# A change to a kernel

A Trainium2 kernel in Tile. Each change is traced through the code before it is run; then its result is given, and at the end why.

## The inputs

From the reference program:

~~~python
D_MODEL = 1024
BATCH = 1
SEQ = 2048
DEPTH = 2
N_A_LAYERS = DEPTH // 2
N_B_LAYERS = DEPTH - N_A_LAYERS
GLA_HEADS = 4
GLA_KEY_DIM = D_MODEL // 2
GLA_VAL_DIM = D_MODEL
GLA_HEAD_K = GLA_KEY_DIM // GLA_HEADS
GLA_HEAD_V = GLA_VAL_DIM // GLA_HEADS
GLA_GATE_RANK = 16
GLA_GATE_NORMALIZER = 16.0
GLA_CHUNK = 64
GLA_SPLITS = [GLA_KEY_DIM, 2 * GLA_KEY_DIM, 2 * GLA_KEY_DIM + GLA_VAL_DIM, 2 * GLA_KEY_DIM + 2 * GLA_VAL_DIM]
GLA_IN_DIM = 2 * GLA_KEY_DIM + 2 * GLA_VAL_DIM + GLA_GATE_RANK
SB_HEADS = 16
SB_HEAD_DIM = D_MODEL // SB_HEADS
SB_WIDTH = SB_HEADS * SB_HEAD_DIM
SB_QBLOCK = 128
RMS_EPS = 1e-6
kernel_name = 'yoco_gla_stickbreaking_adaln'
_first_inputs = setup_inputs
_narrow_inputs = setup_inputs
~~~

The reference program's inputs, by name, type and shape:

~~~text
x: float32 [1, 2048, 1024]
c: float32 [1, 1024]
norm_gain: float32 [2, 1024]
w_ada: float32 [2, 1024, 3072]
b_ada: float32 [2, 3072]
gla_w_in: float32 [1, 1024, 3088]
gla_w_gk2: float32 [1, 16, 512]
gla_b_gk: float32 [1, 512]
gla_o_gain: float32 [1, 256]
gla_w_out: float32 [1, 1024, 1024]
kv_gain: float32 [1024]
kv_w_ada: float32 [1024, 2048]
kv_b_ada: float32 [2048]
w_kv: float32 [1024, 2048]
sb_w_in: float32 [1, 1024, 2048]
sb_w_out: float32 [1, 1024, 1024]
final_gain: float32 [1024]
~~~

## The kernel

This version passes the check below.

~~~python
from contextlib import ExitStack
import numpy as np
import concourse.bass as bass
import concourse.tile as tile
from concourse import mybir
from concourse._compat import with_exitstack
F32 = mybir.dt.float32
F32R = mybir.dt.float32r
AF = mybir.ActivationFunctionType
ALU = mybir.AluOpType
PSUM = bass.MemoryType.PSUM
DRAM = bass.MemoryType.DRAM
P = 128
D = 1024
KT = D // P
SEQ = 2048
TG = 512
NG = SEQ // TG
GH = 4
GV = 256
SBP = 8
EPS = 1e-6
VECS = (("c", 8), ("b_ada", 48), ("norm_gain", 16), ("kv_b_ada", 16), ("kv_gain", 8),
        ("final_gain", 8), ("b_gk", 4), ("o_gain", 2))
GN = 16.0
QS = 128.0 ** -0.5
SCALE_B = 64.0 ** -0.5
@with_exitstack
def yoco_kernel(ctx: ExitStack, tc: tile.TileContext, I: dict, O: dict):
    nc = tc.nc
    cpool = ctx.enter_context(tc.tile_pool(name="cpool", bufs=1))
    act = ctx.enter_context(tc.tile_pool(name="act", bufs=12))
    wraw = ctx.enter_context(tc.tile_pool(name="wraw", bufs=3))
    wsp = ctx.enter_context(tc.tile_pool(name="wsp", bufs=10))
    m4 = ctx.enter_context(tc.tile_pool(name="m4", bufs=14))
    m2 = ctx.enter_context(tc.tile_pool(name="m2", bufs=22))
    pl = ctx.enter_context(tc.tile_pool(name="pl", bufs=4, space=PSUM))
    pz = ctx.enter_context(tc.tile_pool(name="pz", bufs=2, space=PSUM))
    pw = ctx.enter_context(tc.tile_pool(name="pw", bufs=2, space=PSUM))
    po = pl
    dram = ctx.enter_context(tc.tile_pool(name="dram", bufs=1, space=DRAM))
    def t2(name, dt=F32):
        return m2.tile([P, TG], dt, tag="m2", name=name)
    def t4(name, shape, dt=F32):
        return m4.tile(shape, dt, tag="m4", name=name)
    def tact(name):
        return act.tile([P, 2, TG], F32R, tag="act", name=name)
    def bank(pool, name):
        return pool.tile([P, 512], F32, tag=pool.name, name=name)
    ctx.enter_context(tc.manual_schedule(engines={mybir.EngineType.PE}))
    ident = cpool.tile([P, P], F32, tag="ident", name="ident")
    nc.gpsimd.memset(ident, 1.0)
    nc.gpsimd.affine_select(ident, ident, pattern=[[-1, P]], compare_op=ALU.is_equal,
                            fill=0.0, base=0, channel_multiplier=1)
    mean_d = cpool.tile([P, P], F32, tag="mean_d", name="mean_d")
    nc.vector.memset(mean_d, 1.0 / D)
    mean_v = cpool.tile([P, P], F32, tag="mean_v", name="mean_v")
    nc.vector.memset(mean_v, 1.0 / GV)
    ones = cpool.tile([P, 1], F32, tag="ones", name="ones")
    nc.vector.memset(ones, 1.0)
    epsc = cpool.tile([P, 1], F32, tag="epsc", name="epsc")
    nc.vector.memset(epsc, EPS)
    vecs = cpool.tile([P, sum(n for _, n in VECS)], F32, tag="vecs", name="vecs")
    nc.sync.dma_start(vecs, I["vecs"])
    off, V = 0, {}
    for name, n in VECS:
        V[name] = vecs[:, off:off + n]
        off += n
    c_col, b_ada, norm_gain = V["c"], V["b_ada"], V["norm_gain"]
    kv_b_ada, kv_gain, final_gain = V["kv_b_ada"], V["kv_gain"], V["final_gain"]
    b_gk, o_gain = V["b_gk"], V["o_gain"]
    s_col = cpool.tile([P, KT], F32, tag="s_col", name="s_col")
    nc.scalar.activation(s_col, c_col, AF.Sigmoid)
    nc.vector.tensor_tensor(s_col, s_col, c_col, op=ALU.mult)
    mods = {}
    def load_half(name, src, hf):
        raw = wraw.tile([P, 4, 256], F32, tag="wraw", name=f"wr_{name}_{hf}")
        nc.sync.dma_start(raw, src[:, 4 * hf:4 * hf + 4, :])
        hi = wsp.tile([P, 4, 256], F32R, tag="wsp", name=f"wh_{name}_{hf}")
        lo = wsp.tile([P, 4, 256], F32R, tag="wsp", name=f"wl_{name}_{hf}")
        return raw, hi, lo
    def load_split(name, src):
        out = []
        for hf in range(2):
            raw, hi, lo = load_half(name, src, hf)
            nc.scalar.activation(hi, raw, AF.Copy)
            nc.vector.tensor_tensor(lo, raw, hi.bitcast(F32), op=ALU.subtract)
            out += [(hi[:, j], lo[:, j]) for j in range(4)]
        return out
    def load_scaled(name, src, out, mod, acc):
        a, b = mod
        for hf in range(2):
            raw, hi, lo = load_half(name, src, hf)
            out += [(hi[:, j], lo[:, j]) for j in range(4)]
            for j in range(4):
                kt = 4 * hf + j
                s = a[:, kt:kt + 1]
                nc.scalar.activation(hi[:, j], raw[:, j], AF.Copy, scale=s)
                nc.vector.scalar_tensor_tensor(lo[:, j], raw[:, j], s, hi[:, j].bitcast(F32),
                                               op0=ALU.mult, op1=ALU.subtract)
                s = b[:, kt:kt + 1]
                if kt == 0:
                    nc.vector.tensor_scalar(acc, raw[:, j], s, None, op0=ALU.mult)
                else:
                    nc.vector.scalar_tensor_tensor(acc, raw[:, j], s, acc, op0=ALU.mult, op1=ALU.add)
                yield
    def mm3(out, w, blk, x, order=range(KT), first=True, last=True):
        end = len(order) - 1
        for i, kt in enumerate(order):
            hi, lo = w[kt]
            hi = hi[:, blk * P:(blk + 1) * P]
            lo = lo[:, blk * P:(blk + 1) * P]
            nc.tensor.matmul(out, hi, x[kt][0], start=first and i == 0, stop=False)
            nc.tensor.matmul(out, hi, x[kt][1], start=False, stop=False)
            nc.tensor.matmul(out, lo, x[kt][0], start=False, stop=last and i == end)
            yield
    def urgent():
        return tc.high_priority(offset=1000)
    def result(gen):
        while True:
            try:
                next(gen)
            except StopIteration as e:
                return e.value
    def run(gen):
        for _ in gen:
            pass
    def chain(*gens):
        for x in gens:
            yield from x
    def weave(main, *sides):
        for i, _ in enumerate(main):
            for gen, start, every in sides:
                if i >= start and (i - start) % every == 0:
                    next(gen, None)
    def sumsq_steps(name, xs):
        acc = t2(f"ss_{name}")
        for i, x in enumerate(xs):
            if i == 0:
                nc.scalar.activation(acc, x, AF.Square)
            else:
                s = t2(f"sq_{name}_{i}")
                nc.scalar.activation(s, x, AF.Square)
                nc.vector.tensor_tensor(acc, acc, s, op=ALU.add)
            yield
        return acc
    def rstd(name, sq, mean):
        ms = bank(po, f"ms_{name}")
        sq = sq if isinstance(sq, list) else [sq]
        for i, x in enumerate(sq):
            nc.tensor.matmul(ms, mean, x, start=i == 0, stop=i == len(sq) - 1)
        r = t2(f"r_{name}")
        q = t2(f"rq_{name}")
        nc.scalar.activation(r, ms, AF.Ln, bias=epsc)
        nc.scalar.activation(r, r, AF.Exp, scale=-0.5)
        nc.scalar.activation(q, r, AF.Square)
        nc.vector.scalar_tensor_tensor(q, ms, epsc, q, op0=ALU.add, op1=ALU.mult)
        nc.vector.tensor_scalar(q, q, -0.5, 1.5, op0=ALU.mult, op1=ALU.add)
        nc.vector.tensor_tensor(r, r, q, op=ALU.mult)
        return r
    def split(hi, lo, src):
        nc.scalar.activation(hi, src, AF.Copy)
        nc.vector.tensor_tensor(lo, src, hi.bitcast(F32), op=ALU.subtract)
        return hi, lo
    def ada_rows(name, w, j, pool):
        acc = t4(f"aa_{name}_{j}", [P, D])
        for kt in range(KT):
            raw = pool.tile([P, D], F32, tag=pool.name, name=f"wa_{name}_{j}_{kt}")
            nc.sync.dma_start(raw, w[kt * P:(kt + 1) * P, j * D:(j + 1) * D])
            s = s_col[:, kt:kt + 1]
            if kt == 0:
                nc.vector.tensor_scalar(acc, raw, s, None, op0=ALU.mult)
            else:
                nc.vector.scalar_tensor_tensor(acc, raw, s, acc, op0=ALU.mult, op1=ALU.add)
            yield
        return acc
    def ada_sum(pc, acc):
        for f in range(8):
            nc.tensor.matmul(pc[:, f:f + 1], acc[:, f * P:(f + 1) * P], ones, start=True, stop=True)
    def new_cond(name, n):
        mods[name] = cpool.tile([P, 8 * n], F32, tag=f"cond_{name}", name=f"cond_{name}")
        return mods[name]
    def ada(name, w, b, j0, n):
        cond = new_cond(name, n)
        for j in range(n):
            acc = yield from ada_rows(name, w, j0 + j, wraw)
            for _ in range(3):
                yield
            pc = bank(po, f"pc_{name}_{j}")
            ada_sum(pc, acc)
            nc.vector.tensor_tensor(cond[:, 8 * j:8 * j + 8], pc[:, 0:8],
                                    b[:, 8 * (j0 + j):8 * (j0 + j) + 8], op=ALU.add)
            yield
    def modulation(name, gain, cond):
        a = cpool.tile([P, KT], F32, tag=f"a_{name}", name=f"a_{name}")
        nc.vector.scalar_tensor_tensor(a, cond[:, 8:16], 1.0, gain, op0=ALU.add, op1=ALU.mult)
        return a, cond[:, 0:8]
    x1_d = [dram.tile([P, KT, TG], F32, tag=f"x1_{g}", name=f"x1_{g}") for g in range(NG)]
    xn_d = [dram.tile([P, KT, 2, TG], F32, tag=f"xn_{g}", name=f"xn_{g}") for g in range(NG)]
    og_d = [dram.tile([P, SBP, TG], F32, tag=f"og_{g}", name=f"og_{g}") for g in range(NG)]
    def load_x(g, i, name="x"):
        t = t4(f"{name}_{g}_{i}", [P, 2, TG])
        nc.sync.dma_start(t, I["x"][g][:, 2 * i:2 * i + 2, :])
        return [t[:, 0], t[:, 1]]
    def normed_in(T):
        r = rstd(f"x{T.g}", T.ss, mean_d)
        yield
        yield
        for i in range(4):
            xs = load_x(T.g, i, "xx")
            for j in range(2):
                modulate(T, 2 * i + j, xs[j], r)
                yield
    def modulate(T, kt, src, r):
        a, b = mods["l0m"]
        a, b = a[:, kt:kt + 1], b[:, kt:kt + 1]
        name = f"h_{T.g}_{kt}"
        h = tact(name) if kt < 4 else t4(name, [P, 2, TG], F32R)
        xn = t2(f"xn_{T.g}_{kt}")
        if r is not None:
            nc.vector.tensor_tensor(xn, src, r, op=ALU.mult)
            src = xn
        if r is None and kt % 2:
            nc.vector.tensor_scalar(xn, src, a, b, op0=ALU.mult, op1=ALU.add)
        else:
            nc.scalar.activation(xn, src, AF.Identity, bias=b, scale=a)
        T.hs.append(split(h[:, 0], h[:, 1], xn))
    def start():
        T = start_group(0)
        xs = sum((load_x(0, i) for i in range(4)), [])
        sq = []
        for kt in range(KT):
            sq.append(t2(f"sq_x0_{kt}"))
            nc.scalar.activation(sq[kt], xs[kt], AF.Square)
        r = rstd("x0", sq, mean_d)
        for kt in range(KT):
            eng = nc.gpsimd if kt % 2 else nc.vector
            eng.tensor_tensor(xs[kt], xs[kt], r, op=ALU.mult)
        w = I["w_ada"][0]
        accs = [None, None]
        accs[0] = yield from ada_rows("l0", w, 0, act)
        cond = new_cond("l0", 2)
        pc = bank(po, "pc_l0")
        rows = ada_rows("l0", w, 1, act)
        for _ in range(4):
            next(rows)
        ada_sum(pc[:, 0:8], accs[0])
        accs[1] = yield from rows
        ada_sum(pc[:, 8:16], accs[1])
        with urgent():
            nc.vector.tensor_tensor(cond, pc[:, 0:16], b_ada[:, 0:16], op=ALU.add)
            mods["l0m"] = modulation("l0", norm_gain[:, 0:8], cond)
        gate_weights()
        ahead.append(next(blocks))
        for kt in range(KT):
            modulate(T, kt, xs[kt], None)
        return T
    masks = cpool.tile([P, 2, TG], mybir.dt.bfloat16, tag="masks", name="masks")
    nc.gpsimd.memset(masks, 1.0)
    nc.gpsimd.memset(masks[:, 0].rearrange("p (c t) -> p c t", t=64)[:, :, 0:1], 0.0)
    nc.gpsimd.memset(masks[:, 1].rearrange("p (c t) -> p c t", t=128)[:, :, 0:1], 0.0)
    states = [t4(f"state{i}", [P, GH, GV]) for i in range(2)]
    nc.gpsimd.memset(states[0], 0.0)
    lrw = cpool.tile([P, KT, 32], F32R, tag="lrw", name="lrw")
    gk2 = cpool.tile([32, 512], F32, tag="gk2", name="gk2")
    def gate_weights():
        raw = m2.tile([P, KT, 16], F32, tag="m2", name="lrw_raw")
        nc.sync.dma_start(raw, I["w_lr"])
        nc.scalar.activation(lrw[:, :, 0:16], raw, AF.Copy)
        nc.vector.tensor_tensor(lrw[:, :, 16:32], raw, lrw[:, :, 0:16].bitcast(F32), op=ALU.subtract)
        nc.sync.dma_start(gk2[0:16], I["w_gk2"])
        nc.sync.dma_start(gk2[16:32], I["w_gk2"])
    def gate_low_rank(T):
        pr = bank(po, f"plr_{T.g}")
        for kt in range(KT):
            nc.tensor.matmul(pr[0:32], lrw[:, kt], T.hs[kt][0], start=kt == 0, stop=False)
            nc.tensor.matmul(pr[0:32], lrw[:, kt], T.hs[kt][1], start=False, stop=kt == KT - 1)
        T.lr = t2(f"lr_{T.g}")
        with urgent():
            nc.vector.tensor_copy(T.lr[0:32], pr[0:32])
    def gate(T, h):
        n = f"{T.g}_{h}"
        u = bank(po, f"u_{n}")
        nc.tensor.matmul(u, gk2[:, h * P:(h + 1) * P], T.lr[0:32], start=True, stop=True)
        bg = b_gk[:, h:h + 1]
        gk = t2(f"gk_{n}")
        e = t2(f"e_{n}")
        nc.vector.tensor_scalar(gk, u, bg, 0.0, op0=ALU.add, op1=ALU.min)
        nc.scalar.activation(e, u, AF.Abs, bias=bg)
        nc.scalar.activation(e, e, AF.Exp, scale=-1.0)
        nc.scalar.activation(e, e, AF.Ln, bias=1.0)
        nc.vector.tensor_tensor(gk, gk, e, op=ALU.subtract)
        b64 = e
        b128 = t2(f"b128_{n}")
        b64c = b64.rearrange("p (c t) -> p c t", t=64)
        b128c = b128.rearrange("p (c t) -> p c t", t=128)
        nc.vector.tensor_tensor_scan(b64, masks[:, 0], gk, 0.0, ALU.mult, ALU.add)
        nc.vector.tensor_tensor_scan(b128, masks[:, 1], gk, 0.0, ALU.mult, ALU.add)
        bl = m2.tile([P, 8], F32, tag="bl", name=f"bl_{n}", bufs=2)
        nc.vector.tensor_scalar(bl[:, 0:4], b128c[:, :, 127], 1.0 / GN, None, op0=ALU.mult)
        nc.vector.tensor_scalar(bl[:, 4:8], b64c[:, 0::2, 63], 1.0 / GN, None, op0=ALU.mult)
        G = Piece()
        G.ke, G.kf, G.kn, G.qe, G.qf = gk, t2(f"kf_{n}"), t2(f"kn_{n}"), b64, b128
        nc.scalar.activation(G.ke, b64, AF.Exp, scale=-1.0 / GN)
        for s in range(4):
            nc.scalar.activation(G.kf[:, s * P:(s + 1) * P], b128[:, s * P:(s + 1) * P], AF.Exp,
                                 bias=bl[:, s:s + 1], scale=-1.0 / GN)
            nc.scalar.activation(G.kn[:, s * 64:(s + 1) * 64], b64c[:, 2 * s, :], AF.Exp,
                                 bias=bl[:, 4 + s:5 + s], scale=-1.0 / GN)
        nc.scalar.activation(G.qe, b64, AF.Exp, scale=1.0 / GN)
        nc.scalar.activation(G.qf, b128, AF.Exp, scale=1.0 / GN)
        G.dec = m2.tile([P, 4], F32, tag="dec", name=f"dec_{n}", bufs=3)
        nc.scalar.activation(G.dec, bl[:, 0:4], AF.Exp)
        T.G[h] = G
    def qkv(T, h):
        n = f"{T.g}_{h}"
        wv = next_weight()
        v = t4(f"v_{n}", [P, 4, GV])
        for half in range(2):
            pv = bank(pl, f"pv_{n}_{half}")
            for s in range(2):
                tb = 2 * half + s
                o = pv[:, s * GV:(s + 1) * GV]
                for kt in range(KT):
                    hi, lo = wv[kt]
                    xh = T.hs[kt][0][:, tb * P:(tb + 1) * P]
                    xl = T.hs[kt][1][:, tb * P:(tb + 1) * P]
                    nc.tensor.matmul(o, xh, hi, start=kt == 0, stop=False)
                    nc.tensor.matmul(o, xh, lo, start=False, stop=False)
                    nc.tensor.matmul(o, xl, hi, start=False, stop=kt == KT - 1)
                    if kt % 2:
                        yield
            with urgent():
                nc.scalar.activation(v[:, 2 * half:2 * half + 2], pv, AF.Copy)
        wkq = next_weight()
        G = T.G[h]
        G.v = v
        pk = bank(pl, f"pk_{n}")
        yield from mm3(pk, wkq, 0, T.hs)
        with urgent():
            nc.vector.tensor_tensor(G.ke, pk, G.ke, op=ALU.mult)
            kn = G.kn[:, 0:256].rearrange("p (c t) -> p c t", t=64)
            nc.vector.tensor_tensor(kn, pk.rearrange("p (c t) -> p c t", t=64)[:, 0::2, :], kn, op=ALU.mult)
            nc.vector.tensor_tensor(G.kf, pk, G.kf, op=ALU.mult)
        pq = bank(pl, f"pq_{n}")
        yield from mm3(pq, wkq, 1, T.hs)
        with urgent():
            nc.vector.scalar_tensor_tensor(G.qe, pq, QS, G.qe, op0=ALU.mult, op1=ALU.mult)
            nc.vector.scalar_tensor_tensor(G.qf, pq, QS, G.qf, op0=ALU.mult, op1=ALU.mult)
    def gla(T, h):
        n = f"{T.g}_{h}"
        G = T.G.pop(h)
        psc = bank(pw, f"psc_{n}")
        for s in range(4):
            c0 = s * P
            nc.tensor.matmul(psc[:, c0:c0 + P], G.ke[:, c0:c0 + P], G.qe[:, c0:c0 + P], start=True, stop=True)
            nc.tensor.matmul(psc[0:64, c0 + 64:c0 + P], G.kn[:, s * 64:(s + 1) * 64],
                             G.qe[:, c0 + 64:c0 + P], start=True, stop=True)
            yield
        sc = t2(f"sc_{n}")
        with urgent():
            nc.scalar.activation(sc, psc, AF.Copy)
        sc3 = sc.rearrange("p (c t) -> p c t", t=P)
        nc.gpsimd.affine_select(sc3, sc3, pattern=[[0, 4], [1, P]], compare_op=ALU.is_ge,
                                fill=0.0, base=0, channel_multiplier=-1)
        pkt = bank(pw, f"pkt_{n}")
        for s in range(4):
            nc.tensor.transpose(pkt[:, s * P:(s + 1) * P], G.kf[:, s * P:(s + 1) * P], ident)
        kft = t2(f"kft_{n}")
        with urgent():
            nc.vector.tensor_copy(kft, pkt)
        for _ in range(T.gap):
            yield
        pos = [bank(pz, f"po_{n}_{v2}") for v2 in range(2)]
        old, new = states[T.g % 2][:, h], states[(T.g + 1) % 2][:, h]
        part = t4(f"st_{n}", [P, 3, GV])
        st = [old] + [part[:, i] for i in range(3)] + [new]
        for s in range(4):
            cols = slice(s * P, (s + 1) * P)
            for v2 in range(2):
                nc.tensor.matmul(pos[v2][:, cols], G.v[:, s, v2 * P:(v2 + 1) * P], sc[:, cols],
                                 start=s == 0, stop=False)
            if s % 2 == 0:
                pst = bank(pw, f"pst_{n}_{s}")
            inc = pst[:, (s % 2) * GV:(s % 2 + 1) * GV]
            nc.tensor.matmul(inc, kft[:, cols], G.v[:, s], start=True, stop=True)
            with urgent():
                nc.vector.scalar_tensor_tensor(st[s + 1], st[s], G.dec[:, s:s + 1], inc,
                                               op0=ALU.mult, op1=ALU.add)
            yield
        for _ in range(T.gap - 2):
            yield
        for s in range(4):
            cols = slice(s * P, (s + 1) * P)
            for v2 in range(2):
                nc.tensor.matmul(pos[v2][:, cols], st[s][:, v2 * P:(v2 + 1) * P], G.qf[:, cols],
                                 start=False, stop=s == 3)
            yield
        with urgent():
            ss = result(sumsq_steps(f"o{n}", pos))
        for _ in range(T.gap - 2):
            yield
        r = rstd(f"o{n}", ss, mean_v)
        on = t4(f"on_{n}", [P, 2, TG])
        for v2 in range(2):
            nc.vector.scalar_tensor_tensor(on[:, v2], pos[v2], o_gain[:, v2:v2 + 1], r,
                                           op0=ALU.mult, op1=ALU.mult)
        T.on[h] = on
        yield
    def out_gate(T, h):
        n = f"{T.g}_{h}"
        wg = next_weight()
        for v2 in range(2):
            pg = bank(pl, f"pg_{n}_{v2}")
            yield from mm3(pg, wg, v2, T.hs)
            sg = t2(f"sg_{n}_{v2}")
            nc.scalar.activation(sg, pg, AF.Sigmoid)
            nc.vector.tensor_tensor(sg, pg, sg, op=ALU.mult)
            T.sg[h, v2] = sg
    def gated(T, h):
        on = T.on.pop(h)
        for v2 in range(2):
            sg = T.sg.pop((h, v2))
            nc.vector.tensor_tensor(sg, on[:, v2], sg, op=ALU.mult)
            og = tact(f"og_{T.g}_{h}_{v2}")
            T.og.append(split(og[:, 0], og[:, 1], sg))
    def out_proj(T):
        g = T.g
        gt = mods["g0"]
        T.x1 = []
        for fp in range(4):
            w = next_weight()
            x1 = t4(f"x1_{g}_{fp}", [P, 2, TG])
            nc.sync.dma_start(x1, I["x"][g][:, 2 * fp:2 * fp + 2, :])
            py = [bank(pl, f"py_{g}_{2 * fp + j}") for j in range(2)]
            for hf in range(2) if fp == 0 else ():
                for j in range(2):
                    yield from mm3(py[j], w, j, T.og, range(4 * hf, 4 * hf + 4), hf == 0, hf == 1)
            for j in range(2):
                f = 2 * fp + j
                if fp:
                    yield from mm3(py[j], w, j, T.og)
                nc.vector.scalar_tensor_tensor(x1[:, j], py[j], gt[:, f:f + 1], x1[:, j],
                                               op0=ALU.mult, op1=ALU.add)
                T.x1.append(x1[:, j])
            nc.sync.dma_start(x1_d[g][:, 2 * fp:2 * fp + 2, :], x1)
    def normed_out(T):
        g = T.g
        ss = yield from sumsq_steps(f"y{g}", T.x1)
        for _ in range(10):
            yield
        r = rstd(f"y{g}", ss, mean_d)
        for f in range(KT):
            nc.vector.tensor_tensor(T.x1[f], T.x1[f], r, op=ALU.mult)
            xn = tact(f"x1n_{g}_{f}")
            split(xn[:, 0], xn[:, 1], T.x1[f])
            nc.sync.dma_start(xn_d[g][:, f], xn.bitcast(F32))
            yield
    class Piece:
        pass
    def start_group(g):
        T = Piece()
        T.g, T.hs, T.G, T.on, T.sg, T.og = g, [], {}, {}, {}, []
        T.gap = 8
        return T
    def squares_in(T):
        T.ss = yield from sumsq_steps(f"x{T.g}", (x for i in range(4) for x in load_x(T.g, i)))
    def call(f, *a):
        f(*a)
        yield
    def weight_blocks():
        for g in range(NG):
            seq = [("v", 0), ("kq", 0), ("v", 1), ("kq", 1), ("v", 2), ("kq", 2), ("g", 0),
                   ("v", 3), ("kq", 3), ("g", 1), ("g", 2), ("g", 3)] + [("out0", i) for i in range(4)]
            for kind, i in seq:
                yield load_split(f"{kind}{g}_{i}", I["w_" + kind][i])
    blocks = weight_blocks()
    ahead = []
    def next_weight():
        if not ahead:
            ahead.append(next(blocks))
        w = ahead.pop()
        n = next(blocks, None)
        if n is not None:
            ahead.append(n)
        return w
    sides = []
    def spawn(gen, delay=0, every=1):
        sides.append([gen, delay, every])
        return gen
    def play(main):
        for _ in main:
            for f in list(sides):
                if f[1] > 0:
                    f[1] -= 1
                else:
                    f[1] = f[2] - 1
                    try:
                        next(f[0])
                    except StopIteration:
                        sides.remove(f)
    def heads(T):
        for h in range(GH):
            while T.ready <= h:
                yield
            yield from gla(T, h)
    def gates(T):
        for h in range(GH):
            while h not in T.on or (h, 1) not in T.sg:
                yield
            gated(T, h)
            yield
    def is_ready(T):
        T.ready += 1
        yield
    def layer0():
        T = result(start())
        after = iter(())
        slow = ada("g0", I["w_ada"][0], b_ada, 2, 1)
        for g in range(NG):
            gate_low_rank(T)
            T.ready = 0
            spawn(slow, 3, 8)
            spawn(call(gate, T, 0), 1)
            spawn(after, 6, 2)
            mix, gat = spawn(heads(T)), spawn(gates(T))
            N = start_group(g + 1) if g + 1 < NG else None
            for h, g_h in ((0, ()), (1, ()), (2, (0,)), (3, (1, 2, 3))):
                if h + 1 < GH:
                    spawn(call(gate, T, h + 1), 20)
                yield from qkv(T, h)
                spawn(is_ready(T), 5)
                for i in g_h:
                    if i == 2 and N:
                        spawn(squares_in(N), 2, 2)
                    yield from out_gate(T, i)
            run(mix)
            run(gat)
            into = normed_in(N) if N else prepare_pair(0)
            spawn(into, 4, 5 if N else 4)
            yield from out_proj(T)
            run(into)
            run(slow)
            after = normed_out(T)
            if g == 0:
                slow = ada("kv", I["kv_w_ada"], kv_b_ada, 0, 2)
            if g == 1:
                mods["kvm"] = modulation("kv", kv_gain, mods["kv"])
                slow = ada("l1", I["w_ada"][1], b_ada[:, 24:48], 0, 3)
            if g == 2:
                mods["l1m"] = modulation("l1", norm_gain[:, 8:16], mods["l1"])
                mods["g1"] = mods["l1"][:, 16:24]
            T = N
        last.append(after)
    A, B = slice(0, 64), slice(64, 128)
    def new_weights(p):
        W = Piece()
        W.acc = t2(f"wacc_{p}").rearrange("p (i f) -> p i f", i=2)
        W.w, W.bias = {}, [None, None]
        return W
    def pair_weights(p, W, i):
        which, m = (("w_kv", "kvm"), ("w_qg", "l1m"))[i]
        W.w[which] = []
        return load_scaled(f"{which}{p}", I[which][p], W.w[which], mods[m], W.acc[:, i])
    def pair_bias(p, W, i):
        if W.bias[i] is None:
            pb = bank(pl, f"pb_{p}_{i}")
            W.bias[i] = m2.tile([P, 2], F32, tag="wbias", name=f"wbias_{p}_{i}", bufs=4)
            for j in range(2):
                nc.tensor.matmul(pb[:, j:j + 1], W.acc[:, i, j * P:(j + 1) * P], ones,
                                 start=True, stop=True)
            nc.vector.tensor_copy(W.bias[i], pb[:, 0:2])
        return W.bias[i][:, 0:1], W.bias[i][:, 1:2]
    LIN_STEPS = 4 * KT + 1
    def pair_linear(p, g, W, Ls):
        L = Piece()
        prev = Ls[g - 1] if g else None
        Ls.append(L)
        xs = []
        for kt in range(KT):
            x = tact(f"xb_{p}_{g}_{kt}")
            nc.sync.dma_start(x.bitcast(F32), xn_d[g][:, kt])
            xs.append((x[:, 0], x[:, 1]))
        n = f"{p}_{g}"
        pv = bank(pl, f"lv_{n}")
        yield from mm3(pv, W.w["w_kv"], 1, xs)
        bk, bv = pair_bias(p, W, 0)
        vt = t2(f"vt_{n}")
        nc.scalar.activation(vt, pv, AF.Identity, bias=bv)
        L.last = m2.tile([P, 1], F32, tag="vlast", name=f"vl_{n}", bufs=2)
        nc.gpsimd.tensor_copy(L.last, vt[:, TG - 1:TG])
        dv = t2(f"dv_{n}")
        nc.vector.tensor_tensor(dv[:, 1:], vt[:, 1:], vt[:, 0:TG - 1], op=ALU.subtract)
        if prev is None:
            nc.gpsimd.tensor_copy(dv[:, 0:1], vt[:, 0:1])
        else:
            nc.gpsimd.tensor_tensor(dv[:, 0:1], vt[:, 0:1], prev.last, op=ALU.subtract)
        pk = bank(pl, f"lk_{n}")
        yield from mm3(pk, W.w["w_kv"], 0, xs)
        L.k = t4(f"k_{n}", [P, 2, TG], F32R)
        nc.scalar.activation(L.k[A, 0], pk[A], AF.Identity, bias=bk[A])
        nc.scalar.activation(L.k[B, 1], pk[B], AF.Identity, bias=bk[B])
        nc.vector.scalar_tensor_tensor(L.k[B, 0], pk[A], bk[A], L.k[A, 0].bitcast(F32),
                                       op0=ALU.add, op1=ALU.subtract)
        nc.vector.scalar_tensor_tensor(L.k[A, 1], pk[B], bk[B], L.k[B, 1].bitcast(F32),
                                       op0=ALU.add, op1=ALU.subtract)
        pq = bank(pl, f"lq_{n}")
        yield from mm3(pq, W.w["w_qg"], 0, xs)
        bq, bgt = pair_bias(p, W, 1)
        L.q = t4(f"q_{n}", [P, 2, TG], F32R)
        L.ql = t2(f"ql_{n}", F32R)
        nc.scalar.activation(L.q[A, 0], pq[A], AF.Identity, bias=bq[A])
        nc.scalar.activation(L.q[B, 1], pq[B], AF.Identity, bias=bq[B])
        nc.gpsimd.dma_start(L.q[B, 0].bitcast(F32), L.q[A, 0].bitcast(F32))
        nc.gpsimd.dma_start(L.q[A, 1].bitcast(F32), L.q[B, 1].bitcast(F32))
        nc.vector.scalar_tensor_tensor(L.ql[A], pq[A], bq[A], L.q[A, 0].bitcast(F32),
                                       op0=ALU.add, op1=ALU.subtract)
        nc.vector.scalar_tensor_tensor(L.ql[B], pq[B], bq[B], L.q[B, 1].bitcast(F32),
                                       op0=ALU.add, op1=ALU.subtract)
        pg = bank(pl, f"lg_{n}")
        for i, _ in enumerate(mm3(pg, W.w["w_qg"], 1, xs)):
            yield
            if i == 5:
                pd = bank(pl, f"pd_{n}")
                for s in range(4):
                    nc.tensor.transpose(pd[:, s * P:(s + 1) * P], dv[:, s * P:(s + 1) * P], ident)
                L.v = t4(f"v2_{n}", [P, 4, 2, 2, 64], F32R)
                pd4 = pd.rearrange("p (s h d) -> p s h d", s=4, h=2)
                nc.scalar.activation(L.v[:, :, :, 0], pd4, AF.Copy)
                nc.vector.tensor_tensor(L.v[:, :, :, 1], pd4, L.v[:, :, :, 0].bitcast(F32), op=ALU.subtract)
        L.g = t2(f"g_{n}")
        nc.scalar.activation(L.g, pg, AF.Sigmoid, bias=bgt)
        nc.vector.scalar_tensor_tensor(L.g, pg, bgt, L.g, op0=ALU.add, op1=ALU.mult)
    class Unit:
        def __init__(self, p, g, h, c, Ls, before):
            self.p, self.g, self.h, self.c = p, g, h, c
            self.Ls, self.before = Ls, before
            self.diag = c == g
            self.n = f"{p}_{g}_{h}_{c}"
            self.S, self.split = [], []
        def scores(self, tb):
            L, h, diag = self.Ls[self.g], self.h, self.diag
            k = self.Ls[self.c].k
            mine = slice(64 * h, 64 * h + 64)
            w = (tb + 1) * P if diag else TG
            tcol = slice(tb * P, (tb + 1) * P)
            z = bank(pz, f"z_{self.n}_{tb}")[:, 0:w]
            nc.tensor.matmul(z, L.q[:, h, tcol], k[:, h, 0:w], start=True, stop=False)
            nc.tensor.matmul(z, L.ql[mine, tcol], k[mine, h, 0:w], start=False, stop=True)
            s_ = t2(f"S_{self.n}_{tb}")
            s = s_[:, 0:w]
            nc.scalar.activation(s, z, AF.Sigmoid, scale=SCALE_B)
            nc.scalar.activation(z, z, AF.Sigmoid, scale=-SCALE_B)
            if diag:
                nc.gpsimd.affine_select(s[:, w - P:], s[:, w - P:], pattern=[[-1, P]],
                                        compare_op=ALU.is_gt, fill=0.0, base=0, channel_multiplier=1)
            nc.vector.tensor_tensor_scan(s[:, ::-1], z[:, ::-1], s[:, ::-1],
                                         0.0 if diag else self.before.S[tb][:, 0:1], ALU.mult, ALU.add)
            self.S.append(s_)
        def turn(self, sb):
            t0 = sb if self.diag else 0
            pt = bank(pw, f"pt_{self.n}_{sb}")
            for tb in range(t0, 4):
                nc.tensor.transpose(pt[:, tb * P:(tb + 1) * P], self.S[tb][:, sb * P:(sb + 1) * P], ident)
            hi = t2(f"sh_{self.n}_{sb}", F32R)[:, t0 * P:]
            lo = t2(f"sl_{self.n}_{sb}", F32R)[:, t0 * P:]
            nc.scalar.activation(hi, pt[:, t0 * P:], AF.Copy)
            nc.vector.tensor_tensor(lo, pt[:, t0 * P:], hi.bitcast(F32), op=ALU.subtract)
            self.split.append((hi, lo))
        def values(self, sb):
            if self.diag and sb == 0:
                self.o = bank(po, f"o_{self.n}")
            elif sb == 0:
                self.o = self.before.o
            t0 = sb if self.diag else 0
            o = self.o[:, t0 * P:]
            v = self.Ls[self.c].v[:, sb, self.h].rearrange("p a d -> p (a d)")
            hi, lo = self.split[sb]
            nc.tensor.matmul(o, v, hi, start=self.diag and sb == 0, stop=False)
            nc.tensor.matmul(o, v, lo, start=False, stop=self.c == 0 and sb == 3)
            if self.c == 0 and sb == 3:
                self.finish()
        def finish(self):
            p, g, h = self.p, self.g, self.h
            L = self.Ls[g]
            mine = slice(64 * h, 64 * h + 64)
            other = slice(64 - 64 * h, 128 - 64 * h)
            if h == 0:
                L.o = t2(f"oB_{p}_{g}")
            tmp = t2(f"ot_{p}_{g}_{h}")
            nc.scalar.activation(tmp[mine], self.o[other], AF.Copy)
            nc.vector.tensor_tensor(L.o[mine], self.o[mine], tmp[mine], op=ALU.add)
            if h == 1:
                nc.vector.tensor_tensor(L.o, L.o, L.g, op=ALU.mult)
                if p < SBP - 1:
                    nc.sync.dma_start(og_d[g][:, p], L.o)
                else:
                    last_ogs[g][p] = split(t2(f"ogh_{g}", F32R), t2(f"ogl_{g}", F32R), L.o)
    FINAL_STEPS = 9 * KT + 11 + SBP - 1
    last_ogs = {g: {} for g in range(NG)}
    def final_inputs(g):
        for i in range(SBP - 1):
            og = tact(f"ogs_{g}_{i}")
            raw = og[:, 1].bitcast(F32)
            nc.sync.dma_start(raw, og_d[g][:, i, :])
            last_ogs[g][i] = split(og[:, 0], og[:, 1], raw)
            yield
    def final(g):
        gt = mods["g1"]
        ogs = last_ogs[g]
        x2s = []
        ahead = [load_split(f"f{g}_0", I["w_out1"][0])]
        for fp in range(4):
            w = ahead.pop()
            if fp < 3:
                ahead.append(load_split(f"f{g}_{fp + 1}", I["w_out1"][fp + 1]))
            x2 = t4(f"x2_{g}_{fp}", [P, 2, TG])
            nc.sync.dma_start(x2, x1_d[g][:, 2 * fp:2 * fp + 2, :])
            pys = [bank(pl, f"pf_{g}_{2 * fp + j}") for j in range(2)]
            for hf in range(2):
                for j in range(2):
                    yield from mm3(pys[j], w, j, ogs, range(4 * hf, 4 * hf + 4), hf == 0, hf == 1)
            for j in range(2):
                f = 2 * fp + j
                nc.vector.scalar_tensor_tensor(x2[:, j], pys[j], gt[:, f:f + 1], x2[:, j],
                                               op0=ALU.mult, op1=ALU.add)
                x2s.append(x2[:, j])
        ss = yield from sumsq_steps(f"f{g}", x2s)
        for _ in range(10 if g < NG - 1 else 0):
            yield
        r = rstd(f"f{g}", ss, mean_d)
        for f in range(KT):
            nc.vector.scalar_tensor_tensor(x2s[f], x2s[f], final_gain[:, f:f + 1], r,
                                           op0=ALU.mult, op1=ALU.mult)
            nc.sync.dma_start(O["y"][g][:, f, :], x2s[f])
    LAG_T, LAG_V = 4 + 1, 1
    Ws = {}
    def prepare_pair(p):
        Ws[p] = new_weights(p)
        for i in range(2):
            yield from pair_weights(p, Ws[p], i)
    def layer1(after):
        Ls = {p: [] for p in range(SBP)}
        weave(pair_linear(0, 0, Ws[0], Ls[0]), (after, 2, 4))
        turns, values = [], []
        final_all = chain(*[f(g) for g in range(NG - 1) for f in (final_inputs, final)])
        def step(gens, at):
            for f in gens:
                gen, n, f0, f1 = f[:4]
                want = min(n, int(n * (at - f0) / (f1 - f0) + 1e-6))
                while f[4] < want:
                    next(gen, None)
                    f[4] += 1
        for p in range(SBP):
            for g in range(NG):
                units = []
                for h in range(2):
                    before = None
                    for c in range(g, -1, -1):
                        before = Unit(p, g, h, c, Ls[p], before)
                        units.append(before)
                fill = [[after, 26, 0, 1, 0]] if p == 0 and g < 2 else []
                if p == SBP - 1 and g:
                    if g == 1:
                        fill.append([chain(*[pair_linear(p, i, Ws[p], Ls[p]) for i in (2, 3)]),
                                     2 * LIN_STEPS, 0, 1, 0])
                    else:
                        at = (LAG_T + LAG_V + 2) / (4 * len(units))
                        fill.append([final_all, FINAL_STEPS * (1.3 if g == 2 else 1.7), at, 1, 0])
                elif g + 1 < NG:
                    fill.append([pair_linear(p, g + 1, Ws[p], Ls[p]), LIN_STEPS, 0, 1, 0])
                elif p + 1 < SBP:
                    fill.append([pair_weights(p + 1, Ws[p + 1], 1), KT, 0, 0.4, 0])
                    fill.append([pair_linear(p + 1, 0, Ws[p + 1], Ls[p + 1]), LIN_STEPS, 0, 1, 0])
                if g == 2 and p + 1 < SBP:
                    Ws[p + 1] = new_weights(p + 1)
                    fill.append([pair_weights(p + 1, Ws[p + 1], 0), KT, 0.5, 1, 0])
                steps = [(u, j) for u in units for j in range(4)]
                for i, (u, j) in enumerate(steps):
                    u.scores(j)
                    turns.append((u, j))
                    step(fill, (i + 0.5) / len(steps))
                    if len(values) > LAG_V:
                        v = values.pop(0)
                        v[0].values(v[1])
                    step(fill, (i + 1) / len(steps))
                    if len(turns) > LAG_T:
                        t = turns.pop(0)
                        t[0].turn(t[1])
                        values.append(t)
                for f in fill:
                    if f[0] is not final_all and (f[0] is not after or g):
                        run(f[0])
        while turns or values:
            if turns:
                t = turns.pop(0)
                t[0].turn(t[1])
                values.append(t)
            if len(values) > (LAG_V if turns else 0):
                v = values.pop(0)
                v[0].values(v[1])
        run(final_all)
        run(chain(final_inputs(NG - 1), final(NG - 1)))
    last = []
    play(layer0())
    layer1(last[0])
def _col(a):
    a = np.asarray(a).reshape(-1)
    return np.ascontiguousarray(a.reshape(-1, P).T)
def _blocks(w, n):
    w = np.asarray(w)
    return np.ascontiguousarray(w.reshape(KT, P, w.shape[1] // n, n).transpose(2, 1, 0, 3))
def _pair(a, b, n=P):
    return np.ascontiguousarray(np.concatenate([_blocks(a, n), _blocks(b, n)], axis=3))
def layout(inp):
    inp = {k: np.asarray(v) for k, v in inp.items()}
    wi = inp["gla_w_in"][0]
    kd = 512
    return {
        "x": np.ascontiguousarray(inp["x"][0].reshape(NG, TG, KT, P).transpose(0, 3, 2, 1)),
        "vecs": np.concatenate([_col(inp[{"b_gk": "gla_b_gk", "o_gain": "gla_o_gain"}.get(name, name)])
                                for name, _ in VECS], axis=1),
        "w_ada": inp["w_ada"],
        "kv_w_ada": inp["kv_w_ada"],
        "w_kq": _pair(wi[:, kd:2 * kd], wi[:, 0:kd]),
        "w_v": _blocks(wi[:, 2 * kd:2 * kd + D], 256),
        "w_g": _blocks(wi[:, 2 * kd + D:2 * kd + 2 * D], 256),
        "w_lr": _blocks(wi[:, 2 * kd + 2 * D:], 16)[0],
        "w_gk2": inp["gla_w_gk2"][0],
        "w_out0": _blocks(inp["gla_w_out"][0], 256),
        "w_kv": _pair(inp["w_kv"][:, :D], inp["w_kv"][:, D:]),
        "w_qg": _pair(inp["sb_w_in"][0][:, :D], inp["sb_w_in"][0][:, D:]),
        "w_out1": _blocks(inp["sb_w_out"][0], 256),
    }
def kernel(**inputs):
    import concourse.bacc as _bacc
    from concourse.bass_utils import run_bass_kernel_spmd as _run
    nc = _bacc.Bacc("TRN2", target_bir_lowering=False, num_devices=1)
    arrays, I = {}, {}
    for name, a in layout(inputs).items():
        arrays[f"in_{name}_dram"] = a = np.ascontiguousarray(a)
        I[name] = nc.dram_tensor(f"in_{name}_dram", a.shape, mybir.dt.from_np(a.dtype), kind="ExternalInput").ap()
    O = {"y": nc.dram_tensor("out_y_dram", (NG, P, KT, TG), F32, kind="ExternalOutput").ap()}
    with tile.TileContext(nc) as tc:
        yoco_kernel(tc, I, O)
    r = _run(nc, [arrays], core_ids=[0])
    y = r.results[0]["out_y_dram"]
    return np.ascontiguousarray(y.transpose(0, 3, 2, 1).reshape(1, SEQ, D))
~~~

## The check

Each version is built for the chip and then run in the instruction-level simulator with its race detector on. The run must end, and the outputs must be finite and agree with the reference within bounds. A version can fail by a data race, a semaphore race, a deadlock, NaN or inf, wrong values, a read of memory that it has not written, or a refusal by the build. The simulator fills memory that was never written with NaN and refuses most reads of bytes that still belong to an earlier tile. Tile gives a tile its slot at its first write; tiles of one tag take their slots in the order in which the code first writes them, while other ready work may be reordered; a deadlock over slots is found when the kernel is built.

## Change 1, to the kernel above

~~~diff
--- before.py
+++ after.py
@@ -608,15 +608,16 @@
         yield from mm3(pq, W.w["w_qg"], 0, xs)
         bq, bgt = pair_bias(p, W, 1)
         L.q = t4(f"q_{n}", [P, 2, TG], F32R)
-        L.ql = t2(f"ql_{n}", F32R)
+        L.ql = t4(f"ql_{n}", [P, 2, TG], F32R)
         nc.scalar.activation(L.q[A, 0], pq[A], AF.Identity, bias=bq[A])
         nc.scalar.activation(L.q[B, 1], pq[B], AF.Identity, bias=bq[B])
-        nc.gpsimd.dma_start(L.q[B, 0].bitcast(F32), L.q[A, 0].bitcast(F32))
-        nc.gpsimd.dma_start(L.q[A, 1].bitcast(F32), L.q[B, 1].bitcast(F32))
-        nc.vector.scalar_tensor_tensor(L.ql[A], pq[A], bq[A], L.q[A, 0].bitcast(F32),
+        nc.vector.scalar_tensor_tensor(L.ql[A, 0], pq[A], bq[A], L.q[A, 0].bitcast(F32),
                                        op0=ALU.add, op1=ALU.subtract)
-        nc.vector.scalar_tensor_tensor(L.ql[B], pq[B], bq[B], L.q[B, 1].bitcast(F32),
+        nc.vector.scalar_tensor_tensor(L.ql[B, 1], pq[B], bq[B], L.q[B, 1].bitcast(F32),
                                        op0=ALU.add, op1=ALU.subtract)
+        for x in L.q, L.ql:
+            nc.gpsimd.dma_start(x[B, 0].bitcast(F32), x[A, 0].bitcast(F32))
+            nc.gpsimd.dma_start(x[A, 1].bitcast(F32), x[B, 1].bitcast(F32))
         pg = bank(pl, f"lg_{n}")
         for i, _ in enumerate(mm3(pg, W.w["w_qg"], 1, xs)):
             yield
@@ -641,12 +642,11 @@
         def scores(self, tb):
             L, h, diag = self.Ls[self.g], self.h, self.diag
             k = self.Ls[self.c].k
-            mine = slice(64 * h, 64 * h + 64)
             w = (tb + 1) * P if diag else TG
             tcol = slice(tb * P, (tb + 1) * P)
             z = bank(pz, f"z_{self.n}_{tb}")[:, 0:w]
             nc.tensor.matmul(z, L.q[:, h, tcol], k[:, h, 0:w], start=True, stop=False)
-            nc.tensor.matmul(z, L.ql[mine, tcol], k[mine, h, 0:w], start=False, stop=True)
+            nc.tensor.matmul(z, L.ql[:, h, tcol], k[:, h, 0:w], start=False, stop=True)
             s_ = t2(f"S_{self.n}_{tb}")
             s = s_[:, 0:w]
             nc.scalar.activation(s, z, AF.Sigmoid, scale=SCALE_B)
~~~

### Trace

1. The diff, hunk by hunk.
 - `L.ql` changes from `t2(..., F32R)` (tag m2, 2048 bytes per partition) to `t4(..., [P, 2, TG], F32R)` (tag m4, 4096 bytes per partition, 14 slots).
 - The two vector writes move from `L.ql[A]`, `L.ql[B]` to `L.ql[A, 0]`, `L.ql[B, 1]`.
 - The two q copies now come after those writes and sit in a loop over `L.q, L.ql`, four `nc.gpsimd.dma_start` in all.
 - `scores` loses `mine`; its second matmul contracts 128 partitions of `L.ql[:, h, tcol]` with `k[:, h, 0:w]`. The PSUM bank z is unchanged.

2. Does the wider contraction keep the value? For h = 0, `L.k[A, 0]` holds rounded k and `L.k[B, 0]` holds `pk[A] + bk[A] - hi`, its low part. `L.q[:, 0]` holds q hi in both halves, so matmul 1 gives qhi·khi + qhi·klo. With ql in both halves, matmul 2 gives qlo·khi + qlo·klo. Before it gave qlo·khi only. The sum is now the full product. For h = 1, k hi is in B and k lo in A, and `L.ql[B, 1]` is copied to A. The same holds.

3. Is every byte of ql written before `scores` reads it? Quarter [A,0] is written by vector, [B,0] by the DMA from [A,0], [B,1] by vector, [A,1] by the DMA from [B,1]. All four 64-partition quarters are covered for 512 columns. The DMAs move 4-byte data to 4-byte data through a bitcast, SBUF to SBUF, with no cast. Tile tracks these accesses, so the DMA completion is waited for by the matmul. This closes.

4. Are the operands legal? `scalar_tensor_tensor` has PSUM `pq[A]` and one SBUF tensor `L.q[A, 0]`, with pointer scalar `bq[A]`; the start partitions are 0, and 64 for B. The output `L.ql[B, 1]` starts at partition 64. Matmul operands are both F32R from partition 0, K = 128, into the same bank; `start=True` on the first and False on the second is unchanged. Nothing is refused here.

5. SBUF space: m4 slots were already 4096 bytes (`[P, 2, TG]` F32), and m2 keeps 22 slots. Allocation does not grow. What grows is the number of m4 tiles alive.

6. Count m4 in the ordinary pair at g = 3: k0..k3 and v0..v3 (8), q3, ql3 (10), and the fill `pair_linear(p + 1, 0, ...)` writes k, q, ql, v (14). There are 14 slots. q2 and ql2 are last read by the g = 2 scores, earlier in PE order. It fits exactly.

7. Count at p = 0, g = 0, beside the last `normed_out`: x1_3 has 4 tiles, then k0, q0, ql0, v0 and k1, q1, ql1, v1, making 12. By g = 1, `after` has been given 26 more steps and its 26 yields (8 + 10 + 8) are covered. The layer-0 `states` tiles have had their last use. It fits.

8. Count at p = 7, g = 1, where the fill chains `pair_linear` for groups 2 and 3. k0..k3 and v0..v3 are 8; q1, ql1, q2, ql2, q3, ql3 are 6. That makes 14, again exact. q0 and ql0 ended with the g = 0 scores; v0 of pair 6 ends 6 steps or so into g = 0. It fits.

9. Count at p = 7, g = 2. The fill is now `final_all`, whose `final(0)` does `x2 = t4(f"x2_{g}_{fp}", ...)` for fp = 0..3. Group 3 still has to read every k and every v: 8 tiles pinned. q3 and ql3 are pinned: 10. q2 and ql2 are read until the last `scores` of g = 2: 12. Two slots remain for four x2 tiles. In the old code q2 and q3 made 10, and 10 + 4 = 14 exactly. Now 12 + 4 = 16 against 14.

10. Can an x2 tile be released before all four exist? `x2s` collects all of them, `sumsq_steps` reads all eight halves, and only after `r = rstd(...)` does the loop scale them and `nc.sync.dma_start(O["y"]...)` read each for the last time. r depends on x2_0_3 through ss. So none of the four is released before the fourth is written.

11. Can q2 and ql2 be released first? g = 2 has 3 + 3 = 6 units, 24 steps. FINAL_STEPS = 9·8 + 11 + 8 - 1 = 90, times 1.3 = 117 steps, from at = (5 + 1 + 2)/24 = 0.333 to 1. `final_inputs(0)` takes 7 yields; `final(0)` takes 4·16 = 64 yields of matmul, 8 of squares and 10 of waiting. So rstd is issued on about step 90 of 117, at fraction 0.333 + 0.667·0.77 = 0.85, about step 20 of 24. The scores of u = (h 1, c 0), j = 0..3, are steps 20 to 23, and at least the last ones come after that rstd matmul. PE is under `tc.manual_schedule(engines={mybir.EngineType.PE})`, so it keeps this order.

12. The cycle: x2_0_2 needs a slot in m4. Free slots come only from q2 and ql2, whose last reader is the score matmul of the final g = 2 step. That matmul stands behind the `ms_f0` matmul in PE order, which needs ss, which needs x2_0_2 and x2_0_3. It closes earlier too: pf_0_4 and pf_0_5 cannot be evacuated without x2_0_2, the o bank holds a third pl slot, pf_0_6 takes the fourth and pf_0_7 has none, near yield 7 + 48 + 4 = 59 of 117, fraction 0.67. PE stops there with scores still ahead.

13. Could some other m4 tile free a slot? v0..v3 are read by `values` in g = 3, k0..k3 by its `scores`, and q3 and ql3 by its `scores`, all later on PE. q1 and ql1 are already counted as gone. No other t4 name is written in this phase. The shortage of two slots stands on every schedule of the other engines.

14. Weighing: the arithmetic, coverage and operand legality of the new ql are sound, and every earlier phase fits 14 slots. At pair 7, group 2, 16 tiles must live together in 14 slots, with the releasing reads behind the blocked work on in-order PE. The forecast is a deadlock over m4 slots, met when the kernel is scheduled during the build.

Verdict before the run: it deadlocks (chance of passing: 3 in 100).

### Result

The version deadlocked.

~~~text
DeadlockException: Deadlock detected!
Tile x2_0_2_24332 (needed by I-24333, InstDMACopy from kernel.py::718) is waiting for a slot of tag 'm4' of pool 'm4' (bufs=14); all of that tag's slots are held by k_7_0_22638, k_7_1_23159, k_7_2_23461, k_7_3_23742, q_7_2_23524, q_7_3_23808, ql_7_2_23525, ql_7_3_23809, v2_7_0_22961, v2_7_1_23287, v2_7_2_23586, v2_7_3_23879, x2_0_0_24126, x2_0_1_24228.
Tile ogs_1_5_24641 (needed by I-24642, InstDMACopy from kernel.py::705) is waiting for a slot of tag 'act' of pool 'act' (bufs=12); all of that tag's slots are held by ogs_0_0_24059, ogs_0_1_24063, ogs_0_2_24067, ogs_0_3_24073, ogs_0_4_24077, ogs_0_5_24081, ogs_0_6_24085, ogs_1_0_24619, ogs_1_1_24623, ogs_1_2_24629, ogs_1_3_24633, ogs_1_4_24637.
Tile wh_f1_1_1_24682 (needed by I-24684, InstActivation from kernel.py::86) is waiting for a slot of tag 'wsp' of pool 'wsp' (bufs=10); all of that tag's slots are held by wh_f0_3_0_24322, wh_f0_3_1_24328, wh_f1_0_0_24664, wh_f1_0_1_24670, wh_f1_1_0_24676, wl_f0_3_0_24323, wl_f0_3_1_24329, wl_f1_0_0_24665, wl_f1_0_1_24671, wl_f1_1_0_24677.
Tile pf_0_7_24429 (needed by I-24458, InstMatmult from kernel.py::113) is waiting for a slot of tag 'pl' of pool 'pl' (bufs=4); all of that tag's slots are held by o_7_2_0_2_24042, pf_0_4_24334, pf_0_5_24335, pf_0_6_24428.
Tile wr_f1_3_0_25031 (needed by I-25032, InstDMACopy from kernel.py::78) is waiting for a slot of tag 'wraw' of pool 'wraw' (bufs=3); all of that tag's slots are held by wr_f1_1_1_24680, wr_f1_2_0_24776, wr_f1_2_1_24782.
If the tiles on a line above must be live at the same time, raise bufs= for their tag or give some of them another tag.
  line 844, in kernel: with tile.TileContext(nc) as tc:
~~~

## Trying a fix

Steps 9 and 12 found this fault: x2_0_2 waits for m4 while its 14 slots hold k, v2, q, ql and two x2 tiles, and pf_0_7 finds pl full. Repair can supply two slots; the act tag has room in final, and SBUF is nearly full for larger pools.

~~~diff
--- before.py
+++ after.py
@@ -715,5 +715,5 @@
             if fp < 3:
                 ahead.append(load_split(f"f{g}_{fp + 1}", I["w_out1"][fp + 1]))
-            x2 = t4(f"x2_{g}_{fp}", [P, 2, TG])
+            x2 = act.tile([P, 2, TG], F32, tag="act", name=f"x2_{g}_{fp}")
             nc.sync.dma_start(x2, x1_d[g][:, 2 * fp:2 * fp + 2, :])
             pys = [bank(pl, f"pf_{g}_{2 * fp + j}") for j in range(2)]
~~~

Without x2, m4 holds at most 12 tiles at pair 7, group 2. In act, seven ogs and four x2 tiles make 11 of 12; the xb tiles had their last matmuls in group 1. Later ogs tiles wait only for earlier final work, which needs none of them. Slot size and SBUF total stay the same. The remaining risk is a later fault that the deadlock hid, such as a race around the four q and ql copies. Chance of passing: 90 in 100.

The patched version passed the check.

The run confirms that x2 fits in act and that the change's values, copies and wider contraction pass; the patched version was not run on a chip. The patch cures the fault and keeps the whole change. It gives up room for early loads: with seven ogs and four x2 tiles of one group in act, one slot is left for the next group's ogs, where five were left before.

## Why change 1 failed

The deciding rule: a slot is freed only after its tile's last reader, and `manual_schedule` keeps PE in code order, so a reader behind blocked work cannot free it. Before the change ql sat in m2, and eight k and v tiles, two q tiles and four x2 tiles filled m4 exactly.

On a chip. The build stops while the instructions are being ordered, so no program exists and nothing reaches a chip.

The trace in hindsight. The forecast was right, by the true cause. Steps 9 to 12 decided it. Step 11's fractions recount: 0.333 + 0.667·0.77 is about 0.85, near step 20 of 24; step 12's yield 59 gives about 0.67. The failing build agrees with step 13: no other m4 tile frees a slot. The patched version leaves the earlier phases' m4 tiles as they were and passes, so the claims of steps 6 to 8 that they fit hold. It also leaves the new ql untouched, so steps 2 to 4, on values, coverage and operands, are borne out as far as the check compares them.

To carry over. When a tile moves to another tag, count that tag's live tiles in every phase, including the tail where different work is woven in, and check whether the reads that would free a slot stand behind the blocked work on an engine kept in code order.
